# A change to a kernel

A Trainium2 kernel in Tile. Each change is traced through the code before it is run; then its result is given, and at the end why.

## The inputs

From the reference program:

~~~python
D_MODEL = 1024
BATCH = 1
SEQ = 512
DEPTH = 1
CHUNK = 64
HEAD_DIM = 64
N_HEADS_SB = 4
N_HEADS_CH = 8
CONV_CH = 256
CONV_WIDTH = 3
N_PREV_CHUNKS = 8
BAND = (N_PREV_CHUNKS + 1) * CHUNK
REL_CLIP = 128
Q_BLOCK = 128
D_SB = N_HEADS_SB * HEAD_DIM
D_CH = N_HEADS_CH * HEAD_DIM
D_MIX = D_SB + D_CH + CONV_CH
D_IN = 3 * D_SB + 3 * D_CH + 3 * CONV_CH
N_OUT_GROUPS = D_MIX // HEAD_DIM
D_FF = ((8 * D_MODEL // 3 + 255) // 256) * 256
EPS = 1e-6
CONV_CH_2 = D_MODEL
CONV_WIDTH_2 = 31
N_Q_HEADS = 16
N_KV_HEADS = 2
GROUP = N_Q_HEADS // N_KV_HEADS
ATTN_W = N_Q_HEADS * HEAD_DIM
KV_W = N_KV_HEADS * HEAD_DIM
WINDOW = 128
BLOCK = 128
ROPE_THETA = 10000.0
PEER_HEADS = 8
N_KEYS = 128
N_EXPERTS = N_KEYS * N_KEYS
PEER_DKEY = 256
PEER_DHALF = PEER_DKEY // 2
PEER_TOPK = 16
PEER_CHUNK = 128
IN_COLS = 2 * CONV_CH_2 + ATTN_W + 2 * KV_W + 2 * D_MODEL
NEG = -1e30
_drawn_inputs = setup_inputs
def setup_inputs(seed=0):
    out = dict(first_inputs(seed))
    for name, value in second_inputs(seed + 1).items():
        if name != "x":
            out[name + "_2"] = value
    return out
def setup_inputs(seed=0):
    import zlib
    import numpy as np
    out = dict(_drawn_inputs(seed))
    spreads = {}
    factors = {'q_norm_w': 4.404,
     'k_norm_w': 5.506,
     'out_norm_w': 3.567,
     'ffn_norm_w': 4.873,
     'norm1_g_2': 8.0,
     'b_in_2': 8.0,
     'conv_b_2': 64.0,
     'conv_ln_g_2': 64.0,
     'conv_ln_b_2': 64.0,
     'attn_sinks_2': 200.0,
     'norm2_g_2': 64.0,
     'final_g_2': 23.037}
    for name, (base, spread) in spreads.items():
        noise = np.random.default_rng([zlib.crc32(name.encode()), seed]).standard_normal(out[name].shape)
        drawn = base * np.exp(spread * noise) if base else spread * noise
        out[name] = __import__('jax').numpy.asarray(drawn.astype(out[name].dtype))
    for name, factor in factors.items():
        out[name] = (out[name] * factor).astype(out[name].dtype)
    return out
~~~

## The kernel

This version passes the check below. Parts that the changes do not touch are left out, as marked.

~~~python
import math
from itertools import chain
from contextlib import ExitStack
import numpy as np
import concourse.bass as bass
import concourse.tile as tile
from concourse import mybir
F32 = mybir.dt.float32
F32R = mybir.dt.float32r
BF16 = mybir.dt.bfloat16
I32 = mybir.dt.int32
U32 = mybir.dt.uint32
AF = mybir.ActivationFunctionType
ALU = mybir.AluOpType
AX = mybir.AxisListType
PSUM = bass.MemoryType.PSUM
DRAM = bass.MemoryType.DRAM
P = 128
T = 512
D = 1024
KT = 8
NB = 4
EPS = 1e-6
# ... lines 24 to 29 stand in the diff
VORD = list(range(NOCT - 1, NOCT - 1 - NRES, -1)) + list(range(NOCT - NRES))
PAR = {}
_n = 0
for _name, _w in (("attn_norm", 8), ("out_norm", 8), ("ffn_norm", 8), ("qn", 1), ("kn", 1), ("cw1", 6),
                  ("norm1", 8), ("b_in", 42), ("cw2", 248), ("cb2", 8), ("ln_g", 8), ("ln_b", 8),
                  ("norm2", 8), ("final", 8), ("inv", 1), ("sinks", 16), ("bv", 128), ("rbc", 8)):
# ... lines 36 to 38 left out
U_GLU = 24 + 8 + 66
NU_BASE = U_GLU + 42 + 24 + 16
class Merge:
    def __init__(self, **width):
        self.t = 0.0
        self.width = width
        self.active = []
        self.queue = {k: [] for k in width}
    def spawn(self, lane, gen):
        self.queue[lane].append(gen)
        self.fill(lane)
    def fill(self, lane):
        while self.queue[lane] and sum(e[2] == lane for e in self.active) < self.width[lane]:
            self.active.append([self.t, self.queue[lane].pop(0), lane])
    def side(self, lanes=None):
        s = min((e for e in self.active if lanes is None or e[2] in lanes), key=lambda e: e[0])
        self.t = max(self.t, s[0])
        try:
            cost, gap = next(s[1])
        except StopIteration:
            self.active.remove(s)
            self.fill(s[2])
            return
        self.t += cost
        s[0] = self.t + gap
    def drain(self, lanes):
        while any(e[2] in lanes for e in self.active):
            self.side()
    def run(self, gen):
        out = []
        def top():
            out.append((yield from gen))
        for cost in top():
            if isinstance(cost, tuple):
                self.drain(cost)
                continue
            self.t += cost
            while self.active and min(e[0] for e in self.active) <= self.t:
                self.side()
        return out[0]
def body(tc, a, upto=None, auto=False):
    nc = tc.nc
    V, S, G, PE = nc.vector, nc.scalar, nc.gpsimd, nc.tensor
    with ExitStack() as ctx:
        if not auto:
            ctx.enter_context(tc.manual_schedule())
        def mkpool(stack, name, **k):
# ... lines 86 to 99 stand in the diff
        ones = cst.tile([P, P], F32, name="ones")
        V.memset(ones, 1.0)
        nones = cst.tile([P, P], F32, name="nones")
        V.memset(nones, -1.0)
        half = cst.tile([P, 64], F32, name="half")
        V.memset(half, -0.5)
        ident = cst.tile([P, P], F32, name="ident")
        G.affine_select(ident, ones, pattern=[[1, P]], base=0, channel_multiplier=-1,
                        compare_op=ALU.is_equal, fill=0.0)
        ntri = cst.tile([P, P], F32, name="ntri")
        G.affine_select(ntri, nones, pattern=[[-1, P]], base=0, channel_multiplier=1,
                        compare_op=ALU.is_ge, fill=0.0)
        AHEAD = 2
# ... lines 113 to 119 stand in the diff
            i -= NU_BASE
            return (a["u"], i // 2) if i < 128 else (a["v"], (i - 128) // 2)
        def feed(upto_unit):
            upto_unit = min(upto_unit, NU)
            while st["split"] < upto_unit:
                i = st["split"]
                while st["dma"] < min(i + 3, NU):
# ... lines 127 to 133 stand in the diff
                lo = wp.tile([P, D], F32R, tag="wlo", name=f"w{i}l", bufs=3)
                S.activation(hi, r, AF.Copy)
                lo_plan.get(i, V).tensor_tensor(lo, r, hi.bitcast(F32), ALU.subtract)
                parts[i] = (hi, lo)
                st["split"] += 1
# ... lines 139 to 152 left out
        def mm3(out, lh, ll, rh, rl, first, last):
            PE.matmul(out, lh, rl, start=first, stop=False)
            PE.matmul(out, ll, rh, start=False, stop=False)
            PE.matmul(out, lh, rh, start=False, stop=last)
        ph = ExitStack()
# ... lines 158 to 170 stand in the diff
            for k in range(n):
                lh, ll = prod()
                mm3(o, lh, ll, hs[k][0], hs[k][1], k == 0, k == n - 1)
                yield 0.65
            return o
        def split(src, name, scale=None, lo_eng=V):
            h, l = t2(name + "h", F32R), t2(name + "l", F32R)
            if scale is None:
                S.activation(h, src, AF.Copy)
                lo_eng.tensor_tensor(l, src, h.bitcast(F32), ALU.subtract)
            else:
# ... lines 182 to 221 stand in the diff
        def group_norm(g):
            yg = y_tok[g // 2][:, :, (g % 2) * 64:(g % 2) * 64 + 64]
            sq = wk.tile([P, NB, 64], F32, tag="gsq", name=f"gsq{g}", bufs=2)
            S.activation(sq, yg, AF.Square)
            s_ = wk.tile([P, 3, NB], F32, tag="gst", name=f"gst{g}", bufs=4)
            V.tensor_reduce(s_[:, 0], sq, axis=AX.X, op=ALU.add)
            V.tensor_scalar(s_[:, 1], s_[:, 0], 1.0 / 64, EPS, ALU.mult, ALU.add)
            G.tensor_tensor(s_[:, 2], s_[:, 1], half[:, :NB], ALU.pow)
            V.tensor_tensor(yg, yg, s_[:, 2][:, :, None].to_broadcast([P, NB, 64]), ALU.mult)
        def y_transpose(k):
            pt = psd(f"yT{k}")
# ... lines 233 to 235 left out
        Q = {}
        def sb_head(h):
# ... lines 238 to 241 left out
            for kb in (3, 2, 1, 0):
# ... lines 243 to 247 left out
                ab = t2(f"ab{h}{kb}")
# ... lines 249 to 281 left out
                y_transpose(h // 2)
            yield 2.1, 0
        def ch_head(h):
            q, k = qb_t[h // 2], kb_t[h // 2]
            rows = slice((h % 2) * 64, (h % 2) * 64 + 64)
            tb = wk.tile([P, 256], F32, tag="tb", name=f"tb{h}", bufs=2)
            nc.scalar.dma_start(tb, a["tb"][h])
            G.memset(tb[0:64, 192:256], NEG)
            sm = wk.tile([P, 2, NB], F32, tag="sm", name=f"sm{h}", bufs=3)
            for qb in range(NB):
                nk = (qb + 1) * P
                near = min(nk, 256)
                far = nk - near
                sc = psd(f"sc{h}{qb}")
                PE.matmul(sc[:, :nk], q[rows, qb * P:(qb + 1) * P], k[rows, :nk], start=True, stop=True)
                s = t2(f"s{h}{qb}")
                rq = qkr[:, 0, h, qb:qb + 1]
                V.scalar_tensor_tensor(s[:, far:nk], sc[:, far:nk], rq, tb[:, 256 - near:], ALU.mult, ALU.add)
                if far:
                    S.activation(s[:, :far], sc[:, :far], AF.Identity, scale=rq, bias=pc("rbc", h))
                m = wk.tile([P, 1], F32, tag="m", name=f"m{h}{qb}", bufs=4)
                V.tensor_reduce(m, s[:, :nk], axis=AX.X, op=ALU.max, negate=True)
                S.activation(s[:, :nk], s[:, :nk], AF.Exp, bias=m, accum_out=sm[:, 0, qb:qb + 1])
                yield nk * 0.00167, 1.8 + nk * 0.002
                pt = psd(f"pt{h}{qb}")
                for kb in range(qb + 1):
                    PE.transpose(pt[:, kb * P:(kb + 1) * P], s[:, kb * P:(kb + 1) * P], ident)
                pT = t2(f"pT{h}{qb}")
                if qb % 2:
                    S.activation(pT[:, :nk], pt[:, :nk], AF.Copy)
# ... lines 312 to 327 left out
        def conv_side(c, ac):
            pt = psd(f"cvt{c}")
            for b in range(NB):
                PE.transpose(pt[:, b * P:(b + 1) * P], ac[:, b * P:(b + 1) * P], ident)
            V.tensor_copy(y_tok[6 + c], pt.rearrange("p (b d) -> p b d", b=NB))
            group_norm(12 + 2 * c)
            group_norm(13 + 2 * c)
# ... lines 335 to 342 stand in the diff
        qkw = cst.tile([P, 1], F32, name="qkw")
        V.tensor_tensor(qkw, pc("qn"), pc("kn"), ALU.mult)
        bsel = cst.tile([P, 2], F32, name="bsel")
        V.memset(bsel, 0.0)
        V.memset(bsel[0:64, 0:1], 1.0)
        V.memset(bsel[64:128, 1:2], 1.0)
        def v_proj(ncol, name, hs):
            per = D // ncol
            outs = [pmm(f"{name}{b}") for b in range(NB)]
            for k in range(KT):
# ... lines 353 to 356 left out
                for b in range(NB):
                    ts = slice(b * P, (b + 1) * P)
# ... lines 359 to 365 stand in the diff
            tmp = wk.tile([P, NB, 2], F32, tag="qkv", name=f"qkv{s}{i}", bufs=2)
            V.tensor_scalar(tmp, s_[:, :8].rearrange("p (b e) -> p b e", b=NB), 1.0 / 64, EPS, ALU.mult, ALU.add)
            G.tensor_tensor(qkr[:, s, 2 * i:2 * i + 2, :].rearrange("p e b -> p b e"), tmp,
                            half[:, :8].rearrange("p (b e) -> p b e", b=NB), ALU.pow)
            if s == 0:
                V.tensor_scalar(qkr[:, 0, 2 * i:2 * i + 2], qkr[:, 0, 2 * i:2 * i + 2], 0.125, None, ALU.mult)
            yield 0.4, 4.0
            if s == 1:
                rb = psd(f"krb{i}")
                for b in range(NB):
                    for e in range(2):
                        PE.matmul(rb[e * 64:(e + 1) * 64, b * P:(b + 1) * P],
                                  qkr[:, 1, 2 * i + e, b:b + 1].to_broadcast([P, 64]), ident,
                                  start=True, stop=True)
                V.tensor_tensor(kb_t[i], kb_t[i], rb, ALU.mult)
                yield 1.7, 0
        def block1():
# ... lines 383 to 410 stand in the diff
            gs = []
            for i in range(6):
# ... lines 413 to 419 stand in the diff
                hc, ac = t2(f"hc{c}"), t2(f"ac{c}")
                V.tensor_tensor(hc, o, gs[2 + c], ALU.mult)
                V.tensor_scalar(ac, hc, pc("cw1", 4 + c), None, ALU.mult)
                for s in (1, 2):
                    V.scalar_tensor_tensor(ac[:, s:], hc[:, :T - s], pc("cw1", 4 - 2 * s + c), ac[:, s:],
# ... lines 425 to 460 stand in the diff
        V.memset(hpi, math.pi / 2)
        def rope_tables():
            pi_ = wk.tile([P, T], I32, tag="t2", name="posi", bufs=NT2)
            nc.scalar.dma_start(pi_, a["pos"].to_broadcast([P, T]))
            ang, kf = t2("ang"), t2("kf")
            V.tensor_copy(ang, pi_)
            V.tensor_scalar(ang, ang, pc("inv"), None, ALU.mult)
            V.tensor_scalar(kf, ang, 1.0 / (2 * math.pi), 12582912.0, ALU.mult, ALU.add)
# ... lines 469 to 477 left out
            S.activation(cos_t, ang, AF.Sin, scale=-1.0, bias=hpi)
            yield 0, 0
        preload("silu_and_others")
        mg.spawn("at", rope_tables())
        acc = run(ffn())
        hid.clear()
        if upto == "x2":
            return dump([xT[:, k] for k in range(KT)])
        perm = cst.tile([P, P], F32, name="perm")
        V.memset(perm, 0.0)
        for g in range(2):
            c = 64 * g
            V.tensor_scalar(perm[:, c:c + 32], ident[:, c + 32:c + 64], -1.0, None, ALU.mult)
            V.tensor_copy(perm[:, c + 32:c + 64], ident[:, c:c + 32])
        identb = cst.tile([P, P], BF16, name="identb")
        V.tensor_copy(identb, ident)
        band = cst.tile([P, 2, 4 * P], BF16, name="band")
        zb = cst.tile([P, P], BF16, name="zb")
        V.memset(zb, 0.0)
        for c in range(8):
            blk = band[:, c // 4, (c % 4) * P:(c % 4 + 1) * P]
            if c == 0:
                V.memset(blk, NEG)
            elif c % 2 == 0:
                G.affine_select(blk, zb, pattern=[[1, P]], base=0, channel_multiplier=-1,
                                compare_op=ALU.is_gt, fill=NEG)
            else:
                G.affine_select(blk, zb, pattern=[[-1, P]], base=0, channel_multiplier=1,
                                compare_op=ALU.is_ge, fill=NEG)
        nsk = cst.tile([P, 16], F32, name="nsk")
# ... lines 508 to 514 stand in the diff
            E, e = (G, "g") if i in CVG else (V, "v")
            acc = t2(f"cy{i}")
            w = lambda j: pc("cw2", i * 31 + j)
            E.tensor_scalar(acc, u, w(30), pc("cb2", i), ALU.mult, ALU.add)
# ... lines 519 to 535 left out
        def layer_norm():
            V.tensor_tensor(s1["v"], s1["v"], s1["g"], ALU.add)
            yield 0, 1.0
            mu = psd("mu")
            PE.matmul(mu, onesd, s1["v"], start=True, stop=True)
            yield 0.9, 0.5
            acc = None
            for i in range(KT):
# ... lines 544 to 553 stand in the diff
            s1.clear()
            cys.clear()
        kt2, v2, q2 = [], [], [None] * KT
        def rope(t, name, put):
            rot = psd(name + "rot")
# ... lines 559 to 567 left out
        def swa(i):
            q, k = q2[i], kt2[0]
            oq = t2(f"oq{i}")
            for n, (pr, e) in enumerate(((0, 0), (0, 1), (1, 0), (1, 1))):
                rows = slice(e * 64, e * 64 + 64)
                head = 2 * i + e
                sc = psd(f"w{i}{n}")
                sv = sc.rearrange("p (b k) -> p b k", b=2)
                PE.matmul(sc, identb, band[:, pr], start=True, stop=False, skip_group_check=True)
                for b in range(2):
                    qb = 2 * pr + b
                    k0 = max(qb - 1, 0) * P
                    PE.matmul(sv[:, b, (P if qb == 0 else 0):], q[rows, qb * P:(qb + 1) * P],
                              k[rows, k0:(qb + 1) * P], start=False, stop=True, skip_group_check=True)
                m = wk.tile([P, 6, 2], F32, tag="m2", name=f"m2{i}{n}", bufs=4)
                sink = nsk[:, head:head + 1].to_broadcast([P, 2])
                V.tensor_reduce(m[:, 0], sv, axis=AX.X, op=ALU.max, negate=True)
                V.scalar_tensor_tensor(m[:, 1], m[:, 0], 0.125, sink, ALU.mult, ALU.min)
                V.tensor_tensor(m[:, 2], m[:, 1], sink, ALU.subtract)
                S.activation(m[:, 3], m[:, 2], AF.Exp)
                s = t2(f"p{i}{n}")
                for b in range(2):
                    S.activation(s[:, b * 256:b * 256 + 256], sv[:, b], AF.Exp, scale=0.125, bias=m[:, 1, b:b + 1],
# ... lines 591 to 605 left out
                for b in range(2):
                    qb = 2 * pr + b
# ... lines 608 to 617 left out
            for b in range(NB):
                PE.transpose(pt[:, b * P:(b + 1) * P], oq[:, b * P:(b + 1) * P], ident)
            os_[i] = split(pt, f"os{i}")
            q2[i] = None
            yield 0.9, 0
# ... lines 623 to 646 stand in the diff
            ga = []
# ... lines 648 to 658 stand in the diff
                V.tensor_tensor(ga[i], ga[i], o, ALU.mult)
            os_.clear()
            yield ("ln",)
            ms = []
            for i in range(KT):
# ... lines 664 to 684 stand in the diff
        ap = mkpool(peer, "ap")
# ... lines 686 to 699 stand in the diff
        itop_ = wk.tile([P, 2, NB, 16], F32, name="itop0"), wk.tile([P, 2, NB, 16], F32, name="itop1")
        iu = wk.tile([P, NB, 16], U32, name="iu")
        IJG = wk.tile([P, NB, 3, P], F32, name="IJG")
        def top16(vals, idx, x, n):
            V.max(vals[:, 0:8], x)
            V.max_index(idx[:, 0:8], vals[:, 0:8], x)
            V.match_replace(x, vals[:, 0:8], x, -3.0e38)
            V.max(vals[:, 8:16], x)
# ... lines 708 to 717 stand in the diff
                yield 0.9, 0.6
                for b in range(NB):
# ... lines 720 to 732 stand in the diff
            V.tensor_copy(ab[:, 0], pos[:, 1])
# ... lines 734 to 746 stand in the diff
            V.reciprocal(best[:, 2, :, 1], best[:, 2, :, 0])
            V.tensor_tensor(IJG[:, :, 2, h * 16:(h + 1) * 16], best[:, 1],
                            best[:, 2, :, 1:2].to_broadcast([P, NB, 16]), ALU.mult)
            yield 0, 1.0
        g_dr = dr.tile([NOCT, P, NTC, 8, TC], F32, name="g_dr")
        a_dr = [dr.tile([P, 8, T], F32, name=f"a_dr{o}") for o in range(NOCT - NRES)]
        def gates():
            for b in range(NB):
# ... lines 755 to 769 left out
                nxt = hots(0)
                for t0 in range(0, P, 4):
                    o0, o1 = nxt
                    if t0 + 4 < P:
                        nxt = hots(t0 + 4)
# ... lines 775 to 781 left out
                    if t0 % TC == TC - 4:
                        n = (b * P + t0) // TC
                        nc.gpsimd.dma_start(g_dr[:, :, n].rearrange("o i j t -> i o j t"),
                                            stage.rearrange("p (o j) t -> p o j t", o=NOCT))
                    yield 0.86, 0.8
# ... lines 787 to 801 stand in the diff
                    r = yield from linear(h2, f"u{o}{j}")
                    S.activation(ao[:, j], r, AF.Gelu)
                if o < NOCT - NRES:
                    nc.scalar.dma_start(a_dr[o], ao)
# ... lines 806 to 809 left out
        h2.clear()
        ph.close()
        ph = ExitStack()
        ctx.enter_context(ph)
        wk = mkpool(ph, "wk3")
# ... lines 815 to 828 stand in the diff
                                ao[:, j].rearrange("p (c t) -> p c t", c=NTC), go[:, :, j, :], ALU.mult)
                wh, wl = split(w, f"wv{o}{j}")
                vh, vl = unit()
                first, last = n == 0 and j == 0, n == NOCT - 1 and j == 7
                for m in range(KT):
                    ms_ = slice(m * P, (m + 1) * P)
                    mm3(acc8[m], vh[:, ms_], vl[:, ms_], wh, wl, first, last)
        sq = None
# ... lines 837 to 849 stand in the diff
    return list(w.reshape(K // P, P, M // P, P).transpose(2, 0, 1, 3).reshape(-1, 8, P, P)
# ... lines 851 to 859 left out
def layout(inp):
# ... lines 861 to 869 left out
    ga, up = units_of(f["w_gate"][0]), units_of(f["w_up"][0])
# ... lines 871 to 901 left out
    rb = f["rel_bias"][0]
# ... lines 903 to 920 left out
    return dict(
# ... lines 922 to 924 left out
        sk=f["peer_sub_keys_2"][0].reshape(16, P, P).transpose(2, 0, 1).reshape(P, 2048),
        pos=f["positions_2"].reshape(1, T),
# ... lines 927 to 942 left out
~~~

## The check

Each version is built for the chip and then run in the instruction-level simulator with its race detector on. The run must end, and the outputs must be finite and agree with the reference within bounds. A version can fail by a data race, a semaphore race, a deadlock, NaN or inf, wrong values, a read of memory that it has not written, or a refusal by the build. The simulator fills memory that was never written with NaN and refuses most reads of bytes that still belong to an earlier tile. Tile gives a tile its slot at its first write; tiles of one tag take their slots in the order in which the code first writes them, while other ready work may be reordered; a deadlock over slots is found when the kernel is built.

## Change 1, to the kernel above

~~~diff
--- before.py
+++ after.py
@@ -24,6 +24,7 @@
 NEG = -1e30
 NFF = 22
 NOCT = 16
+LANES = 4
 TC = 16
 NTC = T // TC
 NRES = 2
@@ -86,14 +87,14 @@
             return stack.enter_context(tc.tile_pool(name=name, bufs=1, **k))
         cst = mkpool(ctx, "cst")
         wp = mkpool(ctx, "wp")
+        hx = mkpool(ctx, "hx")
         dr = mkpool(ctx, "dr", space=DRAM)
         preload = lambda i: nc.scalar.preload_act_table_set(i)
         xT = cst.tile([P, KT, T], F32, name="xT")
         x_in = a["x_t"].rearrange("p (k t) -> p k t", k=KT)
-        for i in range(2):
-            nc.sync.dma_start(xT[:, 4 * i:4 * i + 4], x_in[:, 4 * i:4 * i + 4])
         par = cst.tile([P, NPAR], F32, name="par")
         nc.scalar.dma_start(par, a["par"])
+        nc.sync.dma_start(xT[:, 0:2], x_in[:, 0:2])
         def pc(name, i=0, n=1):
             c = PAR[name][0] + i
             return par[:, c:c + n]
@@ -113,7 +114,7 @@
         NU = NU_BASE + 256
         st = dict(dma=0, split=0, use=0)
         raws, parts = {}, {}
-        lo_plan = {}
+        lo_plan = {NU_BASE + i: G for i in range(128)}
         def src(i):
             if i < NU_BASE:
                 return a["w"], i // 2
@@ -127,7 +128,13 @@
                     j = st["dma"]
                     t, n = src(j)
                     raws[j // 2] = wp.tile([P, 2, D], F32, tag="raw", name=f"raw{j}", bufs=2)
-                    nc.sync.dma_start(raws[j // 2], t[n].rearrange("p (u c) -> p u c", u=2))
+                    pr_ = t[n].rearrange("p (u c) -> p u c", u=2)
+                    if j == 0:
+                        for e in range(2):
+                            nc.sync.dma_start(raws[0][:, e], pr_[:, e])
+                            nc.sync.dma_start(xT[:, 2 + 3 * e:5 + 3 * e], x_in[:, 2 + 3 * e:5 + 3 * e])
+                    else:
+                        nc.sync.dma_start(raws[j // 2], pr_)
                     st["dma"] += 2
                 r = raws[i // 2][:, i % 2, :]
                 hi = wp.tile([P, D], F32R, tag="whi", name=f"w{i}h", bufs=3)
@@ -158,13 +165,12 @@
         ctx.enter_context(ph)
         wk = mkpool(ph, "wk")
         psm = mkpool(ph, "psm", space=PSUM)
-        NT2 = 64
+        NT2 = 49
         def t2(name, dt=F32):
             return wk.tile([P, T], dt, tag="t2", name=name, bufs=NT2)
         def pmm(name):
-            return psm.tile([P, T], F32, tag="mm", name=name, bufs=4)
-        def psd(name):
-            return psm.tile([P, T], F32, tag="sd", name=name, bufs=4)
+            return psm.tile([P, T], F32, tag="ps", name=name, bufs=8)
+        psd = pmm
         def linear(hs, name):
             o = pmm(name)
             n = len(hs)
@@ -182,40 +188,39 @@
                 S.activation(h, src, AF.Copy, scale=scale)
                 lo_eng.scalar_tensor_tensor(l, src, scale, h.bitcast(F32), ALU.mult, ALU.subtract)
             return h, l
-        def sumsq(acc, xk, k, name):
+        def sumsq(acc, xk, k, name, E=V):
             if k == 0:
                 acc = t2(name + "acc")
                 S.activation(acc, xk, AF.Square)
             else:
                 sq = t2(f"{name}sq{k}")
                 S.activation(sq, xk, AF.Square)
-                V.tensor_tensor(acc, acc, sq, ALU.add)
+                E.tensor_tensor(acc, acc, sq, ALU.add)
             return acc
-        def rms_from(acc, name, mean=1.0 / D):
+        def rms_steps(acc, name, out, gap=0.0):
+            yield 0, gap
             s_ = psd(name + "st")
             for b in range(NB):
                 PE.matmul(s_[:, b:b + 1], acc[:, b * P:(b + 1) * P], ones[:, 0:1], start=True, stop=True)
-            v = wk.tile([P, NB], F32, tag="st4", name=name + "v", bufs=4)
-            V.tensor_scalar(v, s_[:, :NB], mean, EPS, ALU.mult, ALU.add)
-            r = wk.tile([P, NB], F32, tag="st4", name=name + "r", bufs=4)
-            G.tensor_tensor(r, v, half[:, :NB], ALU.pow)
+            v = hx.tile([P, 2, NB], F32, tag="r4", name=name + "v", bufs=2)
+            V.tensor_scalar(v[:, 0], s_[:, :NB], 1.0 / D, EPS, ALU.mult, ALU.add)
+            G.tensor_tensor(v[:, 1], v[:, 0], half[:, :NB], ALU.pow)
+            yield 0.3, 1.6
             rb = psd(name + "rb")
             for b in range(NB):
-                PE.transpose(rb[:, b * P:(b + 1) * P], r[:, b:b + 1].to_broadcast([P, P]), ident)
-            return rb
-        def norm_split(acc, wname, name):
-            if acc is None:
-                for k in range(KT):
-                    acc = sumsq(acc, xT[:, k, :], k, name)
-            rb = rms_from(acc, name)
-            hs = []
-            for k in range(KT):
-                t = t2(f"{name}n{k}")
-                V.scalar_tensor_tensor(t, xT[:, k, :], pc(wname, k), rb, ALU.mult, ALU.mult)
-                hs.append(split(t, f"{name}h{k}", lo_eng=(V, G)[k % 2]))
-            return hs
+                PE.transpose(rb[:, b * P:(b + 1) * P], v[:, 1, b:b + 1].to_broadcast([P, P]), ident)
+            r = hx.tile([P, T], F32, tag="rt", name=name + "r", bufs=2)
+            S.activation(r, rb, AF.Copy)
+            out[:] = [v[:, 1], r]
+            yield 0.9, 0.6
+        def norm_in(k, wname):
+            h = hx.tile([P, T], F32R, tag=f"h{k}", name=f"{wname}h{k}")
+            l = hx.tile([P, T], F32R, tag=f"l{k}", name=f"{wname}l{k}")
+            S.activation(h, xT[:, k, :], AF.Copy, scale=pc(wname, k))
+            V.scalar_tensor_tensor(l, xT[:, k, :], pc(wname, k), h.bitcast(F32), ALU.mult, ALU.subtract)
+            return h, l
         preload("natural_log_exp_and_others")
-        mg = Merge(at=2, ln=1, cv=1, cg=1, oh=1)
+        mg = Merge(at=LANES, ln=1, cv=1, cg=1, oh=1)
         run = mg.run
         y_tok = [t2(f"y{k}").rearrange("p (b d) -> p b d", b=NB) for k in range(KT)]
         ys = [None] * KT
@@ -335,8 +340,13 @@
             yield 0.9, 5.0
             y_transpose(6 + c)
             yield 0.9, 0
-        feed(2)
-        hs = norm_split(None, "attn_norm", "n1")
+        feed(1)
+        hs, acc = [], None
+        for k in range(KT):
+            hs.append(norm_in(k, "attn_norm"))
+            acc = sumsq(acc, xT[:, k, :], k, "n1", G)
+        rr = []
+        mg.spawn("ln", rms_steps(acc, "n1", rr, 4.0))
         va = [t2(f"va{i}").rearrange("p (b c) -> p b c", b=2) for i in range(2)]
         qb_t, kb_t, vb = [], [], []
         qkr = cst.tile([P, 2, 8, NB], F32, name="qkr")
@@ -359,7 +369,8 @@
                     mm3(outs[b][:, :ncol], hs[k][0][:, ts], hs[k][1][:, ts], rh, rl, k == 0, k == KT - 1)
                 yield 12 * max(ncol / 512 * 0.2155, 0.056)
             return outs
-        def qk_stat(s, i, o, sq):
+        def qk_stat(s, i, sq):
+            yield 0, 1.5
             s_ = psd(f"qkst{s}{i}")
             for b in range(NB):
                 PE.matmul(s_[:, 2 * b:2 * b + 2], sq[:, b * P:(b + 1) * P], bsel, start=True, stop=True)
@@ -383,28 +394,28 @@
             nonlocal hs
             for i, n in enumerate(("qa0", "qa1", "ka0", "ka1")):
                 o = yield from linear(hs, n)
+                if i == 0:
+                    yield ("ln",)
                 Q[n] = t2(n)
-                S.activation(Q[n], o, AF.Copy, scale=0.125 if i < 2 else 1.0)
+                V.scalar_tensor_tensor(Q[n], o, 0.125 if i < 2 else 1.0, rr[1], ALU.mult, ALU.mult)
             for b, o in enumerate((yield from v_proj(256, "va", hs))):
-                S.activation(va[b // 2][:, b % 2, :], o[:, :256], AF.Copy)
+                S.activation(va[b // 2][:, b % 2, :], o[:, :256], AF.Copy, scale=rr[0][:, b:b + 1])
             for h in range(4):
                 mg.spawn("at", sb_head(h))
             for s in range(2):
                 for i in range(4):
                     o = yield from linear(hs, f"qkb{s}{i}")
+                    t = t2(f"qk{s}{i}")
+                    V.tensor_tensor(t, o, rr[1], ALU.mult)
                     sq = t2(f"qksq{s}{i}")
-                    S.activation(sq, o, AF.Square)
-                    t = t2(f"qk{s}{i}")
+                    S.activation(sq, t, AF.Square)
                     if s == 0:
-                        V.tensor_scalar(t, o, qkw, None, ALU.mult)
-                        qb_t.append(t)
-                    else:
-                        V.tensor_copy(t, o)
-                        kb_t.append(t)
-                    mg.spawn("at", qk_stat(s, i, o, sq))
+                        S.activation(t, t, AF.Copy, scale=qkw)
+                    (qb_t, kb_t)[s].append(t)
+                    mg.spawn("ln", qk_stat(s, i, sq))
             for b, o in enumerate((yield from v_proj(512, "vb", hs))):
                 t = t2(f"vb{b}")
-                S.activation(t, o, AF.Copy)
+                S.activation(t, o, AF.Copy, scale=rr[0][:, b:b + 1])
                 vb.append(t)
             for h in range(8):
                 mg.spawn("at", ch_head(h))
@@ -413,7 +424,9 @@
                 o = yield from linear(hs, f"g{i}")
                 if i < 4:
                     t = t2(f"gbc{i}")
-                    S.activation(t, o, AF.Copy)
+                    V.tensor_tensor(t, o, rr[1], ALU.mult)
+                    if i >= 2:
+                        G.tensor_tensor(t, t, rr[1], ALU.mult)
                     gs.append(t)
                     continue
                 c = i - 4
@@ -425,36 +438,42 @@
                                            ALU.mult, ALU.add)
                 V.tensor_tensor(ac, ac, gs[c], ALU.mult)
                 mg.spawn("at", conv_side(c, ac))
-            yield ("at",)
+            yield ("at", "ln")
             hs = None
-            acc = yield from residual(ys, "wo")
+            acc = yield from residual(ys, "wo", "ffn_norm", fs)
             ys[:] = [None] * KT
             return acc
-        def residual(hs, name):
+        def residual(hs, name, wname, nxt):
             acc = None
             for m in range(KT):
                 o = yield from linear(hs, f"{name}{m}")
                 V.tensor_tensor(xT[:, m, :], xT[:, m, :], o, ALU.add)
+                nxt.append(norm_in(m, wname))
                 acc = sumsq(acc, xT[:, m, :], m, name)
             return acc
         def dump(ts):
             for k in range(KT):
                 nc.sync.dma_start(a["dbg"].rearrange("p (k t) -> p k t", k=KT)[:, k], ts[k])
+        fs = []
         acc = run(block1())
         if upto == "x1":
             return dump([xT[:, k] for k in range(KT)])
-        fs = norm_split(acc, "ffn_norm", "n2")
-        hid = []
+        mg.spawn("ln", rms_steps(acc, "n2", rr, 2.0))
+        hid, ns = [], []
         def ffn():
             for i in range(NFF):
                 og = yield from linear(fs, f"gate{i}")
+                if i == 0:
+                    yield ("ln",)
                 ou = yield from linear(fs, f"up{i}")
-                g_ = t2(f"sg{i}")
-                S.activation(g_, og, AF.Silu)
-                V.tensor_tensor(g_, g_, ou, ALU.mult)
+                g_, u_ = t2(f"sg{i}"), t2(f"su{i}")
+                V.tensor_tensor(g_, og, rr[1], ALU.mult)
+                S.activation(g_, g_, AF.Silu)
+                V.tensor_tensor(u_, ou, rr[1], ALU.mult)
+                V.tensor_tensor(g_, g_, u_, ALU.mult)
                 hid.append(split(g_, f"hid{i}", lo_eng=G))
             fs.clear()
-            return (yield from residual(hid, "down"))
+            return (yield from residual(hid, "down", "norm1", ns))
         cos_t = cst.tile([P, T], F32, name="cos_t")
         sin_t = cst.tile([P, T], F32, name="sin_t")
         hpi = cst.tile([P, 1], F32, name="hpi")
@@ -508,7 +527,7 @@
         V.tensor_scalar(nsk, pc("sinks", 0, 16), -1.0, None, ALU.mult)
         onesd = cst.tile([P, P], F32, name="onesd")
         V.memset(onesd, 1.0 / D)
-        ns = norm_split(acc, "norm1", "n3")
+        mg.spawn("ln", rms_steps(acc, "n3", rr, 2.0))
         cys, s1 = [None] * KT, {}
         CVG = (3, 6)
         def conv31(i, u):
@@ -544,10 +563,10 @@
                 V.tensor_tensor(cys[i], cys[i], mu, ALU.subtract)
                 acc = sumsq(acc, cys[i], i, "ln")
                 yield 0, 0.8
-            rb = rms_from(acc, "ln")
-            yield 1.2, 1.0
+            lr = []
+            yield from rms_steps(acc, "ln", lr, 0.5)
             for i in range(KT):
-                V.scalar_tensor_tensor(cys[i], cys[i], pc("ln_g", i), rb, ALU.mult, ALU.mult)
+                V.scalar_tensor_tensor(cys[i], cys[i], pc("ln_g", i), lr[1], ALU.mult, ALU.mult)
                 S.activation(cys[i], cys[i], AF.Silu, bias=pc("ln_b", i))
                 cs.append(split(cys[i], f"cs{i}", lo_eng=(V, G)[i % 2]))
                 yield 0, 1.2
@@ -623,24 +642,31 @@
         def block2():
             for i in range(KT):
                 ov = yield from linear(ns, f"val{i}")
+                if i == 0:
+                    yield ("ln",)
+                u = t2(f"u{i}")
+                V.tensor_tensor(u, ov, rr[1], ALU.mult)
                 og = yield from linear(ns, f"gl{i}")
                 sg = t2(f"sgl{i}")
-                S.activation(sg, og, AF.Sigmoid, bias=pc("b_in", 8 + i))
-                u = t2(f"u{i}")
-                V.scalar_tensor_tensor(u, ov, pc("b_in", i), sg, ALU.add, ALU.mult)
+                V.tensor_tensor(sg, og, rr[1], ALU.mult)
+                S.activation(sg, sg, AF.Sigmoid, bias=pc("b_in", 8 + i))
+                V.scalar_tensor_tensor(u, u, pc("b_in", i), sg, ALU.add, ALU.mult)
                 mg.spawn("cg" if i in CVG else "cv", conv31(i, u))
             o = yield from linear(ns, "k2")
             kr = t2("kr")
-            S.activation(kr, o, AF.Identity, bias=pc("b_in", 24))
+            V.tensor_tensor(kr, o, rr[1], ALU.mult)
+            S.activation(kr, kr, AF.Identity, bias=pc("b_in", 24))
             mg.spawn("at", rope(kr, "k2", kt2.append))
             vt = t2("v2")
             for b, o in enumerate((yield from v_proj(128, "v2", ns))):
-                V.tensor_tensor(vt[:, b * P:(b + 1) * P], o[:, :P], pc("bv", 0, P), ALU.add)
+                V.scalar_tensor_tensor(vt[:, b * P:(b + 1) * P], o[:, :P], rr[0][:, b:b + 1], pc("bv", 0, P),
+                                       ALU.mult, ALU.add)
                 v2.append(vt[:, b * P:(b + 1) * P])
             for i in range(KT):
                 o = yield from linear(ns, f"q2{i}")
                 t = t2(f"qr{i}")
-                S.activation(t, o, AF.Identity, bias=pc("b_in", 16 + i))
+                V.tensor_tensor(t, o, rr[1], ALU.mult)
+                S.activation(t, t, AF.Identity, bias=pc("b_in", 16 + i))
                 def put(r, i=i):
                     q2[i] = r
                 mg.spawn("at", chain(rope(t, f"q2{i}", put), swa(i)))
@@ -648,11 +674,11 @@
             for i in range(KT):
                 o = yield from linear(ns, f"ga{i}")
                 t = t2(f"ga{i}")
-                S.activation(t, o, AF.Identity, bias=pc("b_in", 34 + i))
+                V.tensor_tensor(t, o, rr[1], ALU.mult)
                 ga.append(t)
             yield ("cv", "cg", "at")
             for i in range(KT):
-                S.activation(ga[i], ga[i], AF.Sigmoid)
+                S.activation(ga[i], ga[i], AF.Sigmoid, bias=pc("b_in", 34 + i))
             mg.spawn("ln", layer_norm())
             for i in range(KT):
                 o = yield from linear(os_, f"ao{i}")
@@ -664,21 +690,22 @@
                 og = yield from linear(ns, f"gc{i}")
                 oc = yield from linear(cs, f"co{i}")
                 t = t2(f"gc{i}")
-                S.activation(t, og, AF.Sigmoid, bias=pc("b_in", 26 + i))
+                V.tensor_tensor(t, og, rr[1], ALU.mult)
+                S.activation(t, t, AF.Sigmoid, bias=pc("b_in", 26 + i))
                 V.tensor_tensor(t, t, oc, ALU.mult)
                 V.tensor_tensor(t, t, ga[i], ALU.add)
                 ga[i] = None
                 ms.append(split(t, f"ms{i}"))
             ns.clear()
             cs.clear()
-            return (yield from residual(ms, "wo2"))
+            return (yield from residual(ms, "wo2", "norm2", hp))
+        hp = []
         acc = run(block2())
         if upto == "x3":
             return dump([xT[:, k] for k in range(KT)])
-        rb = rms_from(acc, "n4")
-        rn = cst.tile([P, T], F32, name="rn")
-        V.tensor_copy(rn, rb)
-        acc = rb = cos_t = sin_t = None
+        for _ in rms_steps(acc, "n4", rr):
+            pass
+        acc = cos_t = sin_t = None
         ph.close()
         peer = ExitStack()
         ctx.enter_context(peer)
@@ -686,14 +713,15 @@
         ph = ExitStack()
         wk = mkpool(ph, "wk2")
         psm = mkpool(ph, "psm2", space=PSUM)
-        NT2 = 28
-        h2 = []
-        for k in range(KT):
-            t = t2(f"h2n{k}")
-            V.scalar_tensor_tensor(t, xT[:, k, :], pc("norm2", k), rn, ALU.mult, ALU.mult)
-            h2.append(split(t, f"h2{k}", lo_eng=(V, G)[k % 2]))
-        sk = wk.tile([P, 16, P], F32, name="sk")
-        nc.scalar.dma_start(sk, a["sk"].rearrange("p (l n) -> p l n", l=16))
+        NT2 = 18
+        h2, hn = [], []
+        def norm2():
+            for k in range(KT):
+                t = t2(f"h2n{k}")
+                S.activation(t, xT[:, k, :], AF.Copy, scale=pc("norm2", k))
+                G.tensor_tensor(t, t, rr[1], ALU.mult)
+                hn.append(t)
+                yield 0, 3.0
         iota = wk.tile([P, P], F32, name="iota")
         G.iota(iota, pattern=[[1, P]], base=0, channel_multiplier=0, allow_small_or_imprecise_dtypes=True)
         stop_ = wk.tile([P, 2, NB, 16], F32, name="stop0"), wk.tile([P, 2, NB, 16], F32, name="stop1")
@@ -708,10 +736,13 @@
             V.max_index(idx[:, 8:16], vals[:, 8:16], x)
         def head_lists(h, qs):
             so, io = stop_[h % 2], itop_[h % 2]
+            sk = wk.tile([P, 2, P], F32, tag="sk", name=f"skeys{h}", bufs=2)
+            nc.sync.dma_start(sk, a["sk"].rearrange("p (l n) -> p l n", l=16)[:, 2 * h:2 * h + 2])
+            yield 0, 3.0
             for c in range(2):
                 s_ = psd(f"sk{h}{c}")
                 for b in range(NB):
-                    PE.matmul(s_[:, b * P:(b + 1) * P], qs[c][:, b * P:(b + 1) * P], sk[:, 2 * h + c, :],
+                    PE.matmul(s_[:, b * P:(b + 1) * P], qs[c][:, b * P:(b + 1) * P], sk[:, c, :],
                               start=True, stop=True)
                 sc = t2(f"skc{h}{c}")
                 S.activation(sc, s_, AF.Copy)
@@ -720,13 +751,14 @@
                     top16(so[:, c, b], iu[:, b], sc[:, b * P:(b + 1) * P], P)
                 V.tensor_copy(io[:, c], iu)
                 yield 0, 4.0
-            ca = wk.tile([P, NB, 16, 16], F32, tag="ca", name=f"ca{h}", bufs=1)
-            V.tensor_tensor(ca, so[:, 0][:, :, :, None].to_broadcast([P, NB, 16, 16]),
-                            so[:, 1][:, :, None, :].to_broadcast([P, NB, 16, 16]), ALU.add)
             best = wk.tile([P, 3, NB, 16], F32, tag="best", name=f"best{h}", bufs=2)
             pos = wk.tile([P, 2, NB, 16], U32, tag="pos", name=f"pos{h}", bufs=2)
             for b in range(NB):
-                top16(best[:, 0, b], pos[:, 0, b], ca[:, b].rearrange("p i j -> p (i j)"), 256)
+                if b % 2 == 0:
+                    ca = t2(f"ca{h}{b}").rearrange("p (b i j) -> p b i j", b=2, i=16)
+                    V.tensor_tensor(ca, so[:, 0, b:b + 2][:, :, :, None].to_broadcast([P, 2, 16, 16]),
+                                    so[:, 1, b:b + 2][:, :, None, :].to_broadcast([P, 2, 16, 16]), ALU.add)
+                top16(best[:, 0, b], pos[:, 0, b], ca[:, b % 2].rearrange("p i j -> p (i j)"), 256)
                 yield 0, 2.0
             ab = wk.tile([P, 2, NB, 16], F32, tag="pab", name=f"pab{h}", bufs=2)
             V.tensor_scalar(pos[:, 1], pos[:, 0], 4, None, ALU.logical_shift_right)
@@ -734,13 +766,13 @@
             V.tensor_scalar(pos[:, 1], pos[:, 0], 15, None, ALU.bitwise_and)
             V.tensor_copy(ab[:, 1], pos[:, 1])
             for c in range(2):
-                eq = wk.tile([P, NB, 16, 16], F32, tag="eq", name=f"eq{h}{c}", bufs=1)
-                E = V
-                E.tensor_tensor(eq, ab[:, c][:, :, :, None].to_broadcast([P, NB, 16, 16]),
-                                iota[:, None, None, 0:16].to_broadcast([P, NB, 16, 16]), ALU.is_equal)
-                E.tensor_tensor(eq, eq, io[:, c][:, :, None, :].to_broadcast([P, NB, 16, 16]), ALU.mult)
-                V.tensor_reduce(IJG[:, :, c, h * 16:(h + 1) * 16], eq, axis=AX.X, op=ALU.add)
-                yield 0, 3.4
+                for b in (0, 2):
+                    eq = t2(f"eq{h}{c}{b}").rearrange("p (b i j) -> p b i j", b=2, i=16)
+                    V.tensor_tensor(eq, ab[:, c, b:b + 2][:, :, :, None].to_broadcast([P, 2, 16, 16]),
+                                    iota[:, None, None, 0:16].to_broadcast([P, 2, 16, 16]), ALU.is_equal)
+                    V.tensor_tensor(eq, eq, io[:, c, b:b + 2][:, :, None, :].to_broadcast([P, 2, 16, 16]), ALU.mult)
+                    V.tensor_reduce(IJG[:, b:b + 2, c, h * 16:(h + 1) * 16], eq, axis=AX.X, op=ALU.add)
+                    yield 0, 1.9
             V.tensor_tensor(best[:, 1], best[:, 0], best[:, 0, :, 0:1].to_broadcast([P, NB, 16]), ALU.subtract)
             S.activation(best[:, 1], best[:, 1], AF.Exp)
             V.tensor_reduce(best[:, 2, :, 0], best[:, 1], axis=AX.X, op=ALU.add)
@@ -787,15 +819,25 @@
             yield 0, 0
         aocts = {}
         def peer_u():
+            mg.spawn("ln", norm2())
             for h in range(8):
                 qs = []
                 for c in range(2):
-                    o = yield from linear(h2, f"pq{h}{c}")
+                    o = yield from linear(hp, f"pq{h}{c}")
                     t = t2(f"pqs{h}{c}")
-                    S.activation(t, o, AF.Copy)
+                    V.tensor_tensor(t, o, rr[1], ALU.mult)
                     qs.append(t)
                 mg.spawn("oh", head_lists(h, qs))
             mg.spawn("oh", gates())
+            yield ("ln",)
+            hp.clear()
+            for k in range(KT):
+                h = hx.tile([P, T], F32R, tag=f"h{k}", name=f"h2h{k}")
+                l = hx.tile([P, T], F32R, tag=f"l{k}", name=f"h2l{k}")
+                S.activation(h, hn[k], AF.Copy)
+                (V, G)[k % 2].tensor_tensor(l, hn[k], h.bitcast(F32), ALU.subtract)
+                h2.append((h, l))
+            hn.clear()
             for o in range(NOCT):
                 ao = ap.tile([P, 8, T], F32, tag="aoct", name=f"aoct{o}", bufs=2)
                 for j in range(8):
@@ -815,14 +857,22 @@
         psm = mkpool(ph, "psm3", space=PSUM)
         NT2 = 12
         acc8 = [psm.tile([P, T], F32, tag="acc", name=f"acc{m}", bufs=8) for m in range(KT)]
-        for n, o in enumerate(VORD):
-            if o in aocts:
-                ao = aocts.pop(o)
-            else:
+        octs = {}
+        def fetch(n):
+            if n >= NOCT:
+                return
+            o = VORD[n]
+            ao = aocts.pop(o, None)
+            if ao is None:
                 ao = ap.tile([P, 8, T], F32, tag="aoct", name=f"aocv{o}", bufs=2)
                 nc.sync.dma_start(ao, a_dr[o])
             go = wk.tile([P, NTC, 8, TC], F32, tag="goct", name=f"goct{o}", bufs=2)
             nc.sync.dma_start(go, g_dr[o])
+            octs[n] = ao, go
+        fetch(0)
+        for n, o in enumerate(VORD):
+            fetch(n + 1)
+            ao, go = octs.pop(n)
             for j in range(8):
                 w = t2(f"wv{o}{j}")
                 V.tensor_tensor(w.rearrange("p (c t) -> p c t", c=NTC),
@@ -837,13 +887,13 @@
         for m in range(KT):
             V.tensor_tensor(xT[:, m, :], xT[:, m, :], acc8[m], ALU.add)
             sq = sumsq(sq, xT[:, m, :], m, "fin")
-        def psd(name):
-            return psm.tile([P, T], F32, tag="acc", name=name, bufs=8)
         acc8 = None
-        rb = rms_from(sq, "fin")
+        psd = pmm = lambda name: psm.tile([P, T], F32, tag="acc", name=name, bufs=8)
+        for _ in rms_steps(sq, "fin", rr):
+            pass
         out = a["out"].rearrange("p (k t) -> p k t", k=KT)
         for m in range(KT):
-            V.scalar_tensor_tensor(xT[:, m, :], xT[:, m, :], pc("final", m), rb, ALU.mult, ALU.mult)
+            V.scalar_tensor_tensor(xT[:, m, :], xT[:, m, :], pc("final", m), rr[1], ALU.mult, ALU.mult)
             nc.sync.dma_start(out[:, m], xT[:, m, :])
 def units_of(w):
     K, M = w.shape
~~~

### Trace

**Step 1. Hunks in order.**
- `LANES = 4`.
- New pool `hx`; the xT load is split, six of its eight slices now loaded inside `feed`.
- `lo_plan` sends 128 u units to G.
- First raw pair loads in halves.
- t2 pool 64 → 49; PSUM tags mm (4) and sd (4) merge into ps (8).
- `rms_steps`/`norm_in` replace `norm_split`; lane "at" 2 → 4.
- Block 1: per-token scale applied after the matmuls; `qk_stat` moves to lane "ln".
- `residual` writes the next h/l tiles; ffn and block 2 multiply by `rr`.
- Second phase: t2 28 → 18, `norm2` fills `hn`, `sk` is loaded per head, ca/eq move into t2.
- `peer_u` projects from `hp`, then builds h2.
- Last phase prefetches octets; final norm through `rr`.

**Step 2. Is all of xT loaded before `norm_in`?** `feed(1)` runs j=0: `xT[:, 2 + 3 * e:5 + 3 * e]` gives 2:5 and 5:8, and 0:2 came earlier. The eight slices are covered, and Tile orders them before the reads.

**Step 3. hx slots.** Tags h0..h7, l0..l7 have one buffer. In block 1 the last `linear(hs, ...)` precedes `residual(ys, "wo", "ffn_norm", fs)`, so attn h/l have had their last reader. The same holds for `fs.clear()`, `ns.clear()` and `hp.clear()` with the linears before them. Tag rt has two slots: n1, n2, n3, ln, n4, fin; while n3 is in use only ln is added. That fits.

**Step 4. Scaling algebra.** `rr[0]` is per token on partitions, `rr[1]` is the broadcast row. va, vb and v2 use `rr[0][:, b:b + 1]`. For the convolution gates, i ≥ 2 gets rr twice, and `hc = o * gs[2 + c]` carries the factor for the raw o. Q, gate, up and the block-2 biases are applied after rr. Each VectorE op has one PSUM operand, and GpSimd sees only SBUF. Values agree.

**Step 5. Can `ch_head` be traced before `qk_stat` writes qkr?** The stats are serial on "ln", about 7 to 9 µs each, spawned at least 5.2 µs apart. After the last spawn comes `v_proj(512, ...)`, 8 × 2.59 = 20.7 µs of main time, before the first `ch_head`. Heads 6 and 7, which need the last stat, come later still. The order holds on the Merge clock.

**Step 6. First-phase t2, 49.** ffn holds 44 hid tiles at the end, plus acc and sq: 46. During i=21 it holds 42 + sg + su + 2 = 46. Lingering Python names do not keep a slot: the passing v2 projection had `o`, `og` and `ov` bound plus four outs on four mm slots. Much of the sb_head body is left out, so its PSUM and t2 demand with four lanes stays open.

**Step 7. SBUF in bytes, visible tiles.** cst about 28,796; wp 40,960; hx 32,768 + 4,096 + 64 = 36,928; t2 49 × 2,048 = 100,352. That is 207,036 of about 212,800. gsq and tb add 4,096 and the small tags roughly 800, leaving under 1 KiB. Unseen tiles decide the rest; nothing printed exceeds the limit.

**Step 8. Second-phase t2, 18: how many tiles are live?** `norm2` yields `0, 3.0`, so with main yields of 0.65 one hn tile appears every five yields. All eight are written by about yield 36. They are last read by `S.activation(h, hn[k], AF.Copy)` and the subtract, after all eight heads. So eight slots are pinned.

Query tiles: each linear gives eight yields, so pqs(h,c) is written after yield 8(2h+c+1). They are last read by the sk matmuls in `head_lists`, on lane oh of width 1.

**Step 9. Walk the oh lane.** Gaps rounded up to main yields: 3.0 → 5; 0.6 → 1; 4.0 → 7; 2.0 → 4; 1.9 → 3; 1.0 → 2. One head takes 5 + 2·(1+7) + 4·4 + 4·3 + 2 = 51 yields.
- Head 0 starts at 17, reads its queries at 22 and 30, ends at 68.
- Head 1 starts at 68, reads at 73 and 81; its eq tiles are written at 105, 108, 111 and 114.
- Head 2 starts at 119, reads at 124 and 132.

At yield 114, 14 query tiles have been written (pqs61 after 112) and four read: 10 live. With hn that is 18, and the last eq tile of head 1 is the nineteenth.

The earlier version on the same count: 16 h2 tiles, a 46-yield head, at most 10 query tiles, ca and eq outside t2. That is about 27 of 28, so the method agrees with the version that passes.

**Step 10. Could a later reader free a slot?** Weight parts are made ahead (`AHEAD = 2`), so PE may reach head 2's first sk matmul at 124 while V waits. That would free pqs20. Then eq passes and pqs70 takes the slot: 8 hn + (15 − 5) query tiles = 18 again.

Next in t2 order is skc20, written by `S.activation(sc, s_, AF.Copy)`. It needs pqs21 or an hn tile. pqs21 is read at yield 132, behind the first u linear on PE, which needs h2. h2 comes from `S.activation(h, hn[k], AF.Copy)`, behind skc20 on ScalarE. The hn tiles wait on that same instruction. The Trainium skill states that the ScalarE queue is strict FIFO, so this closes a cycle: skc20 waits for a slot, and every release lies behind skc20. Only a reordering by the builder across that queue could break it, and `manual_schedule` makes that doubtful.

**Step 11. Remaining places.** `fetch(n + 1)` keeps two octets in two slots of aoct and goct; octet n+2 waits only for readers of n, traced before it. The final `psd` reuses acc slots after the xT adds. Both close.

**Step 12. Weighing.** The clearest finding is the second-phase t2 pool: eight hn tiles plus ten waiting queries fill 18 slots, and ca, eq and skc now need one more. The forecast is a slot deadlock found at build. Behind it come the unseen sb_head demand under four lanes and the thin SBUF margin.

Verdict before the run: it deadlocks (chance of passing: 25 in 100).

### Result

The version deadlocked.

~~~text
DeadlockException: Deadlock detected!
Tile raw24_1919 (needed by I-1920, InstDMACopy from kernel.py::137) is waiting for a slot of tag 'raw' of pool 'wp' (bufs=2); all of that tag's slots are held by raw20_1183, raw22_1268.
Tile tb2_1299 (needed by I-1300, InstDMACopy from kernel.py::293) is waiting for a slot of tag 'tb' of pool 'wk' (bufs=2); all of that tag's slots are held by tb0_1277, tb1_1288.
If the tiles on a line above must be live at the same time, raise bufs= for their tag or give some of them another tag.
  line 988, in kernel: with tile.TileContext(nc) as tc:
~~~

## Trying a fix

Tag `tb` has two slots, held by tb0 and tb1, while the tb2 load waits. `LANES = 4` lets `ch_head(2)` start before head 0 ends. Head 2's load precedes head 0's later `Exp` on ScalarE, and head 2's first read of `tb` precedes head 0's last one on VectorE, so no release is reachable. raw24 only follows: the copies that read raw20 and raw22 are stuck behind that load. Another DMA queue would leave the VectorE cycle, so four tables are needed. Two more 1,024-byte buffers exceed the thin margin of step 7, so t2 slots serve. The same slip: `sm` has three slots for four heads, and steps 8 to 10 count nineteen tiles on second-phase t2's eighteen. There `hn` can borrow an idle aoct buffer.

~~~diff
--- before.py
+++ after.py
@@ -290,8 +290,8 @@
             q, k = qb_t[h // 2], kb_t[h // 2]
             rows = slice((h % 2) * 64, (h % 2) * 64 + 64)
-            tb = wk.tile([P, 256], F32, tag="tb", name=f"tb{h}", bufs=2)
+            tb = wk.tile([P, 256], F32, tag="t2", name=f"tb{h}", bufs=NT2)
             nc.scalar.dma_start(tb, a["tb"][h])
             G.memset(tb[0:64, 192:256], NEG)
-            sm = wk.tile([P, 2, NB], F32, tag="sm", name=f"sm{h}", bufs=3)
+            sm = wk.tile([P, 2, NB], F32, tag="sm", name=f"sm{h}", bufs=LANES)
             for qb in range(NB):
                 nk = (qb + 1) * P
@@ -717,6 +717,7 @@
         h2, hn = [], []
         def norm2():
+            hb = ap.tile([P, KT, T], F32, tag="aoct", name="h2n", bufs=2)
             for k in range(KT):
-                t = t2(f"h2n{k}")
+                t = hb[:, k]
                 S.activation(t, xT[:, k, :], AF.Copy, scale=pc("norm2", k))
                 G.tensor_tensor(t, t, rr[1], ALU.mult)
~~~

Each active head gets its own table and sums. The four tables raise the first-phase t2 demand in the chunk heads to roughly 41 of 49, while dropping tag tb frees 2,048 bytes. The second phase falls to about eleven live t2 tiles at no space cost, since `hn` ends before the second octet needs its buffer. What remains is the unseen PSUM demand of four lanes on eight slots, t2 demand in block 2, and unseen SBUF tiles. Chance of passing: 62 in 100.

The patched version passed the check.

The run confirms that the three edits together remove the reported deadlock; the patched version was not run on a chip. No run tested the `sm` and `hn` hunks alone. The patch cures the fault and keeps four lanes. The second octet now waits for the readers of `hn`. A `tb` tag with `bufs=LANES` would give the four tables too, but by the count of step 7 its 2,048 further bytes exceed the margin; no run tested it. "the copies that read raw20 and raw22 are stuck" is too wide: unit 20's copy precedes the tb2 load.

## Why change 1 failed

A tag whose tile each generator holds across yields needs a slot for each generator that can be open at once, where the release of a slot is otherwise written behind the waiting work on an in-order queue. The rule comes from the code and the message's slot list; the Trainium skill states strict FIFO queues for ScalarE and VectorE. That `manual_schedule` keeps the written order is inferred. With `at=2` at most two heads were open, so two slots sufficed.

On a chip. The build stops while the instructions are being ordered, so no program exists and nothing reaches a chip.

The trace in hindsight. The forecast of a deadlock was right, but for another tag: no step set `tb`'s two slots against four lanes. Step 1 noted "lane "at" 2 → 4", and step 7 counted `tb` only as bytes.

False: step 12, "The clearest finding is the second-phase t2 pool"; the build stopped on `tb` in `wk`.

Steps 7 and 9 recount correctly: 207,036 bytes; 51 yields; 8 + 10 = 18 at yield 114. Whether the second phase would deadlock on 18 slots was not run. The patched version takes the eight `hn` tiles out of that pool, so its pass does not settle it.

Step 6 left `sb_head` open on omitted lines. The patched version builds with four lanes and 49 t2 slots, so that demand does not stop it, and the SBUF tiles fit with the `tb` tag gone. Step 10's guess about reordering stays open.

To carry over. When a change widens the number of interleaved generators, multiply each generator's tiles held across a yield by the new width and compare that with every `bufs=`, since a slot freed only by later-written work on a waiting queue closes a cycle.
